# A change to a kernel

A Trainium2 kernel in Tile for eight cores. Each change is traced through the code before it is run; then its result is given, and at the end why.

## The inputs

From the reference program:

~~~python
D_MODEL = 1024
BATCH = 1
SEQ = 1024
DEPTH = 2
GRID_W = 64
HEAD_DIM = 64
BLOCK = 128
A_HEADS = 8
A_KV = 2
B_HEADS = 8
B_KV = 2
WINDOW = 128
C_HEADS = 16
NA_ROWS = 8
NA_COLS = 16
MEM_LEN = 256
M_HEADS = 4
M_HEAD_DIM = 128
MEM_W = M_HEADS * M_HEAD_DIM
REL_BUCKETS = 32
REL_MAX_DIST = 128
ROPE_THETA = 10000.0
EPS = 1e-6
MIX_EVEN = A_HEADS * HEAD_DIM + B_HEADS * HEAD_DIM + MEM_W
MIX_ODD = C_HEADS * HEAD_DIM + MEM_W
SPLIT_EVEN = [A_HEADS * HEAD_DIM, A_KV * HEAD_DIM, A_KV * HEAD_DIM,
              B_HEADS * HEAD_DIM, B_KV * HEAD_DIM, B_KV * HEAD_DIM,
              MEM_W, MIX_EVEN]
SPLIT_ODD = [C_HEADS * HEAD_DIM, C_HEADS * HEAD_DIM, C_HEADS * HEAD_DIM,
             MEM_W, MIX_ODD]
IN_EVEN = sum(SPLIT_EVEN)
IN_ODD = sum(SPLIT_ODD)
N_EVEN = (DEPTH + 1) // 2
N_ODD = DEPTH // 2
kernel_name = "hybrid_grid_encoder_block"
_drawn_inputs = setup_float32
def setup_float32(seed: int = 0) -> dict:
    key = jax.random.key(0)
    ks = jax.random.split(key, 16)
    f32 = jnp.float32
    nrm = lambda k, shp: jax.random.normal(k, shp, dtype=f32)
    return {
        "x": nrm(ks[0], (BATCH, SEQ, D_MODEL)),
        "mem": nrm(ks[1], (BATCH, MEM_LEN, D_MODEL)),
        "norm_gain": 1.0 + 0.05 * nrm(ks[2], (DEPTH, D_MODEL)),
        "mem_norm_gain": 1.0 + 0.05 * nrm(ks[3], (D_MODEL,)),
        "w_in_even": nrm(ks[4], (N_EVEN, D_MODEL, IN_EVEN)) * D_MODEL ** -0.5,
        "w_out_even": nrm(ks[5], (N_EVEN, MIX_EVEN, D_MODEL)) * MIX_EVEN ** -0.5,
        "q_norm_a": 1.0 + 0.05 * nrm(ks[6], (N_EVEN, HEAD_DIM)),
        "k_norm_a": 1.0 + 0.05 * nrm(ks[7], (N_EVEN, HEAD_DIM)),
        "sink_b": 0.5 * nrm(ks[8], (N_EVEN, B_HEADS)),
        "rel_bias": 0.5 * nrm(ks[9], (REL_BUCKETS, B_HEADS)),
        "w_in_odd": nrm(ks[10], (N_ODD, D_MODEL, IN_ODD)) * D_MODEL ** -0.5,
        "w_out_odd": nrm(ks[11], (N_ODD, MIX_ODD, D_MODEL)) * MIX_ODD ** -0.5,
        "rpb_c": 0.5 * nrm(ks[12], (N_ODD, C_HEADS, 2 * NA_ROWS - 1, 2 * NA_COLS - 1)),
        "w_mem_kv": nrm(ks[13], (DEPTH, D_MODEL, 2 * MEM_W)) * D_MODEL ** -0.5,
        "final_norm_gain": 1.0 + 0.05 * nrm(ks[14], (D_MODEL,)),
    }
def setup_float32(seed=0):
    import zlib
    import numpy as np
    out = dict(_drawn_inputs(seed))
    spreads = {}
    factors = {'norm_gain': 5.645,
     'mem_norm_gain': 8.0,
     'q_norm_a': 8.0,
     'k_norm_a': 8.0,
     'sink_b': 8.0,
     'rel_bias': 3.356}
    for name, (base, spread) in spreads.items():
        noise = np.random.default_rng([zlib.crc32(name.encode()), seed]).standard_normal(out[name].shape)
        drawn = base * np.exp(spread * noise) if base else spread * noise
        out[name] = __import__('jax').numpy.asarray(drawn.astype(out[name].dtype))
    for name, factor in factors.items():
        out[name] = (out[name] * factor).astype(out[name].dtype)
    return out
def setup_inputs():
    return {k: jnp.asarray(v).astype(jnp.bfloat16) for k, v in setup_float32(0).items()}
~~~

## The kernel

This version passes the check below. Parts that the changes do not touch are left out, as marked.

~~~python
from collections import deque
import numpy as np
from concourse import bass, mybir
BF = mybir.dt.bfloat16
F16 = mybir.dt.float16
F32 = mybir.dt.float32
AF = mybir.ActivationFunctionType
ALU = mybir.AluOpType
AX = mybir.AxisListType
EPS = 1e-6
NEG = -1.0e9
GROUPS = [list(range(8))]
# ... lines 13 to 42 left out
    for half in range(2):
# ... lines 44 to 53 left out
def kernel(tc, ins, outs):
# ... lines 55 to 62 left out
    d_id = nc.inline_tensor(np.eye(128, dtype=np.float16), name="ident")
# ... lines 64 to 69 left out
    with ExitStack() as st:
# ... lines 71 to 76 left out
        st.enter_context(tc.manual_schedule(engines={E.PE, E.Activation, E.DVE}))
# ... lines 78 to 82 left out
        def T(shape, dt, name):
            return cp.tile(shape, dt, name=name, tag=shared.get(name, name))
        def W(shape, dt, name, bufs=None, tag=None):
            kw = {} if bufs is None else {"bufs": bufs}
            return wk.tile(shape, dt, name=name, tag=tag or name, **kw)
        def accp():
            return pG.tile([128, 512], F32, name="acc", tag="G")
        def sps():
            return pS.tile([128, 1024], F32, name="S", tag="S")
        def tps():
            return pG.tile([128, 1024], F16, name="PT", tag="G")
        held = []
        def ld(**kw):
            d = nc.sync.dma_start(**kw)
            for b in held:
                after(d, b)
            return d
# ... lines 100 to 107 left out
        xt = T([128, 1024], BF, "xt")
        ld(out=xt[:], in_=ins["x"][0])
        gains = T([1, 4, 1024], BF, "gains")
        ld(out=gains[:, 0:2, :], in_=ins["norm_gain"][:, :].rearrange("(o a) d -> o a d", o=1))
        ident = T([128, 128], F16, "ident")
        ld(out=ident[:], in_=d_id[:])
        wkv = T([128, 8, 512], BF, "wkv")
        ld(out=wkv[:, :, 0:256], in_=we[:, :, 512:768])
        rope = T([128, 128], F32, "rope")
        ld(out=rope[:], in_=d_rope[bass.ds(pid * 128, 128), :])
        gqk = T([128, 2, 64], BF, "gqk")
        ld(out=gqk[:, 1, :], in_=ins["k_norm_a"][0].partition_broadcast(128))
        ld(out=wkv[:, :, 256:512], in_=we[:, :, 1280:1536])
        ld(out=gqk[:, 0, :], in_=ins["q_norm_a"][0].partition_broadcast(128))
        ld(out=gains[:, 2, :], in_=ins["mem_norm_gain"][:].rearrange("(o d) -> o d", o=1))
        ld(out=gains[:, 3, :], in_=ins["final_norm_gain"][:].rearrange("(o d) -> o d", o=1))
        wqa = T([128, 8, 512], BF, "wqa")
        ld(out=wqa[:], in_=we[:, :, 0:512])
        memt = T([128, 2, 1024], BF, "memt")
        ld(out=memt[:], in_=ins["mem"][0].rearrange("(j p) d -> p j d", p=128))
        relb = T([33, 8], BF, "relb")
        nc.vector.memset(relb[32:33, :], 1.0)
        ld(out=relb[0:32, :], in_=ins["rel_bias"][:, :])
        ohb = T([33, 512], BF, "ohb")
        ld(out=ohb[:], in_=d_oh[:])
        wm = T([128, 2, 8, 128], BF, "wm")
# ... lines 134 to 136 left out
        wqb = T([128, 8, 512], BF, "wqb")
        wqm = [T([128, 8, 512], BF, "wqm0")]
# ... lines 139 to 141 left out
        wg0 = T([128, 3, 8, 512], BF, "wg0")
        wout = [T([128, 12, 1024], BF, "wout0")]
        def load_wg(i):
            ld(out=wg0[:, i], in_=we[:, :, 2048 + 512 * i : 2560 + 512 * i])
        def load_wout(l, order=(0, 1, 2)):
            src = ins["w_out_even" if l == 0 else "w_out_odd"][0].rearrange("(k p) n -> p k n", p=128)
            for i in order:
                ld(out=wout[l][:, 4 * i : 4 * i + 4, :], in_=src[:, 4 * i : 4 * i + 4, :])
        ones = T([1, 128], BF, "ones")
        nc.vector.memset(ones[:], 32.0)
        mhalf = T([128, 8], F32, "mhalf")
        nc.gpsimd.memset(mhalf[:], -0.5)
        gb = [T([128, 1024], BF, f"gb{i}") for i in range(4)]
# ... lines 155 to 163 left out
        def rope_gain(dst, gi, sc):
# ... lines 165 to 167 left out
            for a in range(2):
                v = lambda ap: ap.rearrange("p (h a i) -> p h a i", h=2, a=2)
                last = nc.vector.scalar_tensor_tensor(
# ... lines 171 to 178 left out
        def rsqrt_sum(ss, n, width):
            r = W([128, width], F32, f"rt{width}")
            nc.gpsimd.tensor_scalar(r[:], ss, n * EPS, None, op0=ALU.add)
            nc.gpsimd.tensor_tensor(r[:], r[:], mhalf[:, 0:width], op=ALU.pow)
            return r
        def norm_rows(src, gain, dst):
            ss = W([128, 1], F32, "nss")
            junk = W([128, 1024], BF, "njunk", bufs=1)
            nc.scalar.activation(junk[:], src, AF.Square, accum_out=ss[:])
            r = rsqrt_sum(ss[:], 1024, 1)
            for n in range(2):
                c = slice(512 * n, 512 * n + 512)
# ... lines 191 to 210 stand in the diff
                for k in range(4 * n, 4 * n + 4):
                    nc.tensor.transpose(pt[:, 128 * k : 128 * k + 128], src[:, 128 * k : 128 * k + 128], ident[:])
                v = pt[:, 512 * n : 512 * n + 512].rearrange("p (k t) -> p k t", k=4)
                (nc.vector.tensor_copy if n == 0 else nc.scalar.copy)(dst[:, 4 * n : 4 * n + 4], v)
        def proj(hT, w):
# ... lines 216 to 223 left out
        warm = T([128, 512], BF, "warm")
        nc.gpsimd.memset(warm[:], 0.0)
        pw = accp()
        for i in range(4):
            nc.tensor.matmul(pw[:], lhsT=warm[:, 0:128], rhs=warm[:], start=True, stop=True)
        hT0 = T([128, 8, 128], F16, "hT0")
# ... lines 230 to 251 left out
        ps = accp()
# ... lines 253 to 273 left out
        pt = tps()
# ... lines 275 to 286 left out
        def headpair_view(t):
            return t[:].rearrange("p (t g d) -> p g t d", t=4, g=2)
        def transpose4(src, dst):
            pt = tps()
            for j in range(4):
                nc.tensor.transpose(pt[:, 128 * j : 128 * j + 128], src[:, 128 * j : 128 * j + 128], ident[:])
# ... lines 293 to 302 stand in the diff
        nc.vector.tensor_tensor(
# ... lines 304 to 323 stand in the diff
        biasB = T([128, 8, 385], BF, "biasB")
        held.append(hold)
        load_wg(0)
# ... lines 327 to 335 stand in the diff
        load_wg(1)
        load_wout(0, (0, 2, 1))
        nc.gpsimd.tensor_copy(biasB[:, :, 384], sinkb[:])
        nc.gpsimd.tensor_scalar(biasB[:, :, 0:128], biasB[:, :, 0:128], edg[:, 0:1], None, op0=ALU.add)
        nc.gpsimd.tensor_scalar(biasB[:, :, 256:384], biasB[:, :, 256:384], edg[:, 1:2], None, op0=ALU.add)
# ... lines 341 to 348 left out
        ld(out=tdr[:].rearrange("h r c -> (h r) c"), in_=tz[:])
        wgm1 = T([128, 8, 512], BF, "wgm1")
        wqm.append(T([128, 8, 512], BF, "wqm1"))
        ld(out=wqm[1][:], in_=wo_[:, :, 3072:3584])
        ld(out=tdr[:, 4:19, 16:47], in_=ins["rpb_c"][0, bass.ds(pid * 2, 2), :, :])
        ld(out=wgm1[:], in_=wo_[:, :, 4608:5120])
# ... lines 355 to 368 left out
        ld(out=cmask[:], in_=d_cm[:])
# ... lines 370 to 375 left out
        for h in range(2):
            bc = biasC[:, h].rearrange("p u a y b -> p (u a y b)")
            nc.gpsimd.tensor_tensor(bc, bc, cmask[:], op=ALU.add)
        load_qkvg(2)
# ... lines 380 to 439 stand in the diff
                nc.tensor.transpose(d.pt[:, 128 * j : 128 * j + 128], chunk(j), ident[:])
            d.PTs = W([128, 1024], F16, "PTs", bufs=3)
        def pv(dst, PTs, j0, n, vchunk):
            for j in range(n):
                nc.tensor.matmul(
                    dst, lhsT=PTs[:, 128 * (j0 + j) : 128 * (j0 + j) + 128], rhs=vchunk(j),
                    start=(j == 0), stop=(j == n - 1),
                )
        def recip(dn, n):
            rd = W([128, n], F32, f"rd{n}", bufs=4)
            nc.vector.reciprocal(rd[:], dn)
            return rd
        def gated(dst, acc, rd, gate):
# ... lines 453 to 459 stand in the diff
                d.nm = W([128, d.heads], F32, f"nm{d.heads}", bufs=4)
                v = d.S[:].rearrange("p (h k) -> p h k", h=d.heads)[:, :, 0 : d.keys]
                nc.vector.tensor_reduce(d.nm[:], v, axis=AX.X, op=ALU.max, negate=True)
            def ex(d):
                d.dn = W([128, d.heads], F32, f"dn{d.heads}", bufs=4)
# ... lines 465 to 473 left out
            def tr(d):
                transposes(d, d.chunk, sum(d.split) // 128)
            def ev_v(d):
                if d.split[0]:
                    nc.vector.tensor_copy(d.PTs[:, 0 : d.split[0]], d.pt[:, 0 : d.split[0]])
            def ev_s(d):
                a, b = d.split[0], sum(d.split)
                if b > a:
                    nc.scalar.copy(d.PTs[:, a:b], d.pt[:, a:b])
            def pv(d):
                d.acc = accp()
                n = sum(d.split) // 128 // d.heads
                for h in range(d.heads):
                    pv(d.acc[:, d.dv * h : d.dv * h + d.dv], d.PTs, n * h, n, lambda j: d.val(h, j))
            def fin(d):
                rd = recip(d.dn[:], d.heads)
                for h in range(d.heads):
                    y, gate = d.dest(h)
                    gated(y, d.acc[:, d.dv * h : d.dv * h + d.dv], rd[:, h : h + 1], gate)
        y0 = T([128, 1536], F16, "y0")
        gs0 = T([128, 1536], F16, "gs0")
        qbT = T([128, 4, 128], F16, "qbT")
        class ItemA(Item):
            fin_needs = ("gate0",)
            def __init__(d, h):
                d.h, d.g, d.t = h, h // 4, h % 4
            def score(d):
                d.S = sps()
                p = slice(64 * d.g, 64 * d.g + 64)
                for j in range(2):
                    nc.tensor.matmul(
                        d.S[:, 512 * j : 512 * j + 512], lhsT=qaT[p, d.t, :], rhs=every[p, 1 + 4 * j : 5 + 4 * j, 0:128],
                        start=True, stop=True,
                    )
            def val(d, h, j):
                return every[:, 1 + j, 128 + 64 * d.g : 192 + 64 * d.g]
            def dest(d, h):
                c = slice(64 * d.h, 64 * d.h + 64)
                return y0[:, c], gs0[:, c]
# ... lines 513 to 518 stand in the diff
                d.S = sps()
                for g in range(2):
                    p = slice(64 * g, 64 * g + 64)
# ... lines 522 to 532 left out
                return vwin[:, j, 64 * g : 64 * g + 64]
            def dest(d, g):
                o = 512 + 64 * (4 * g + d.t)
# ... lines 536 to 541 stand in the diff
                d.S = sps()
                for h in range(4):
                    nc.tensor.matmul(
                        d.S[:, 256 * h : 256 * h + 256], lhsT=d.qmT[:, h, :],
                        rhs=mall[:, h, 256 * d.l : 256 * d.l + 256], start=True, stop=True,
                    )
            def val(d, h, j):
                return mvs[d.l][:, j, 128 * h : 128 * h + 128]
# ... lines 550 to 673 stand in the diff
        with tc.collective(replica_groups=GROUPS, shared_outs=[hall[:]], sems=1) as cc:
            (recv,) = cc.sems
            cc.remote_dma_broadcast_einops(
                hall[:].rearrange("p r k t -> p r (k t)"), hT1[:].rearrange("p k t -> p (k t)"),
# ... lines 678 to 680 left out
        gsm = T([128, 512], F16, "gsm")
        ym = T([128, 512], F16, "ym")
# ... lines 683 to 693 stand in the diff
        c0s = (0, 8, 24, 32)
        vs = T([128, 4, 4, 128], F16, "vs")
# ... lines 696 to 754 stand in the diff
        class ItemC(Item):
            heads, keys = 2, 384
# ... lines 757 to 764 stand in the diff
                    p = slice(64 * h, 64 * h + 64)
                    nc.tensor.matmul(
                        d.S[:, 512 * h : 512 * h + 384],
                        lhsT=qTc[p, d.half, d.s, :],
# ... lines 769 to 773 left out
            def mx(d):
# ... lines 775 to 783 left out
            def ex(d):
                d.dn = W([128, 2], F32, "dn2", bufs=4)
                d.P = W([128, 1024], F16, "P", bufs=3)
                for h in range(2):
                    nc.scalar.activation(
# ... lines 789 to 797 stand in the diff
                rd = recip(d.dn[:], 2)
                nc.vector.tensor_tensor(
                    yts[d.half][:, d.s].rearrange("p (g d) -> p g d", g=2),
                    d.acc[:, 0:128].rearrange("p (g d) -> p g d", g=2),
# ... lines 802 to 823 stand in the diff
        fill("v0", projT_steps(2, 0, post_v))
        fill("v1", projT_steps(2, 1, post_v))
        fill("vs", vs_steps())
# ... lines 827 to 843 stand in the diff
            cc.remote_dma_broadcast_einops(
                yTr[:], yTc[:].rearrange("p (s t) -> p s t", s=8), remote_sem=recv, rearrange="R p S f -> S p R f"
# ... lines 846 to 862 stand in the diff
            cc.remote_dma_broadcast_einops(oall[:], ob[:], remote_sem=recv, repeat="R p f -> S p R f")
            cc.wait_inc(recv, 16, acquire=[oall[:]])
        nc.sync.dma_start(out=out[0].rearrange("(r p) d -> p r d", p=128), in_=oall[:])
~~~

## The check

Each version is built for the chip and then run in the instruction-level simulator with its race detector on. The run must end, and the outputs must be finite and agree with the reference within bounds. A version can fail by a data race, a semaphore race, a deadlock, NaN or inf, wrong values, a read of memory that it has not written, or a refusal by the build. The simulator fills memory that was never written with NaN and refuses most reads of bytes that still belong to an earlier tile. Tile gives a tile its slot at its first write; tiles of one tag take their slots in the order in which the code first writes them, while other ready work may be reordered; a deadlock over slots is found when the kernel is built. The race detector takes semaphore waits and drains, with what follows from them, as order. Queue order serves between TensorE's matmuls and transposes, except in the row-tile case below; on another engine it does not order a compute instruction's write after an earlier compute instruction's read, whatever the distance. It also counts as data races, when nothing orders them, two engines on one PSUM bank and 32-partition quadrant, reads included; two matmuls from different row tiles of one tiling mode into one bank and quadrant; and two Pool instructions in which different Q7 cores both read or both write the same 16 partitions, the cores being counted from each operand's start partition. A wait on an engine's compute instruction covers its earlier compute instructions. Most reads of SBUF or PSUM bytes last written under another tensor's name are refused, padding included.

## Change 1, to the kernel above

~~~diff
--- before.py
+++ after.py
@@ -191,20 +191,24 @@
                 nc.vector.scalar_tensor_tensor(
                     out=dst[:, c], in0=src[:, c], scalar=r[:], in1=gain[:, c], op0=ALU.mult, op1=ALU.mult
                 )
-        def norm_halves(src, gain, dst):
+        def norm_halves(src, gain, dst, nm):
             ss = W([128, 2], F32, "nss2")
             junk = W([128, 1024], BF, "njunk", bufs=1)
             for n in range(2):
                 c = slice(512 * n, 512 * n + 512)
                 nc.scalar.activation(junk[:, c], src[:, c], AF.Square, accum_out=ss[:, n : n + 1])
+            half = W([128, 512], F32, "nhalf", bufs=1, tag="th")
+            nc.gpsimd.tensor_tensor(half[:], src[:, 0:512], gain[:, 0:512], op=ALU.mult)
             st_ = W([128, 1], F32, "nst")
-            nc.vector.tensor_tensor(st_[:], ss[:, 0:1], ss[:, 1:2], op=ALU.add)
-            r = rsqrt_sum(st_[:], 1024, 1)
-            for n in range(2):
-                c = slice(512 * n, 512 * n + 512)
-                nc.vector.scalar_tensor_tensor(
-                    out=dst[:, c], in0=src[:, c], scalar=r[:], in1=gain[:, c], op0=ALU.mult, op1=ALU.mult
-                )
+            nc.vector.scalar_tensor_tensor(
+                out=st_[:], in0=ss[:, 0:1], scalar=1024 * EPS, in1=ss[:, 1:2], op0=ALU.add, op1=ALU.add
+            )
+            r = W([128, 1], F32, "rt1")
+            nc.gpsimd.tensor_tensor(r[:], st_[:], mhalf[:, 0:1], op=ALU.pow)
+            nc.scalar.activation(dst[:, 0:512], half[:], AF.Copy, scale=r[:])
+            nc.vector.scalar_tensor_tensor(
+                out=dst[:, 512:1024], in0=src[:, 512:1024], scalar=r[:], in1=gain[:, 512:1024], op0=ALU.mult, op1=ALU.mult
+            )
         def transpose8(src, dst):
             pt = tps()
             for n in range(2):
@@ -293,10 +297,13 @@
             nc.vector.tensor_copy(dst, pt[:, 0:512].rearrange("p (t q) -> p t q", t=4))
         hold = rope_gain(cgq, 0, 1.0)
         ps = proj(hT0, wqa)
+        qa_ps = ps
         qa = T([128, 512], F16, "qa")
         sq8 = W([128, 8, 64], F32, "sq8", bufs=1, tag="th")
         nc.scalar.activation(sq8[:].rearrange("p h d -> p (h d)"), ps[:], AF.Square)
         ss8 = W([128, 8], F32, "ss8", bufs=1)
+        mgs = T([128, 2, 1024], F32, "mgs")
+        nc.vector.tensor_tensor(mgs[:, 0, :], memt[:, 0, :], gb[2][:], op=ALU.mult)
         nc.vector.reduce_sum(ss8[:], sq8[:], axis=AX.X)
         r = rsqrt_sum(ss8[:], 64, 8)
         t = rope_of(ps[:], 8, cgq, nc.vector.tensor_tensor)
@@ -304,20 +311,19 @@
             headpair_view(qa), t[:].rearrange("p (g t) d -> p g t d", g=2),
             r[:].rearrange("p (g t) -> p g t", g=2).unsqueeze(3).to_broadcast([128, 2, 4, 64]), op=ALU.mult,
         )
-        memn = T([128, 2, 1024], F16, "memn")
-        mgs = T([128, 2, 1024], F32, "mgs")
-        for j in range(2):
-            ss = W([128, 1], F32, "nss")
-            junk = W([128, 1024], BF, "njunk", bufs=1)
-            nc.scalar.activation(junk[:], memt[:, j, :], AF.Square, accum_out=ss[:])
-            r = rsqrt_sum(ss[:], 1024, 1)
-            mg = mgs[:, j, :]
-            nc.gpsimd.tensor_tensor(mg, memt[:, j, :], gb[2][:], op=ALU.mult)
-            nc.scalar.activation(memn[:, j, :], mg, AF.Copy, scale=r[:])
         ps = accp()
         nc.tensor.matmul(ps[0:8, :], lhsT=relb[:], rhs=ohb[:], start=True, stop=True)
         fb = T([8, 512], BF, "fb")
         nc.scalar.copy(fb[:], ps[0:8, :])
+        memn = T([128, 2, 1024], F16, "memn")
+        mss = W([128, 2], F32, "mss", bufs=1)
+        for j in range(2):
+            junk = W([128, 1024], BF, "njunk", bufs=1)
+            nc.scalar.activation(junk[:], memt[:, j, :], AF.Square, accum_out=mss[:, j : j + 1])
+        mg1 = nc.gpsimd.tensor_tensor(mgs[:, 1, :], memt[:, 1, :], gb[2][:], op=ALU.mult)
+        mr = rsqrt_sum(mss[:], 1024, 2)
+        for j in range(2):
+            nc.scalar.activation(memn[:, j, :], mgs[:, j, :], AF.Copy, scale=mr[:, j : j + 1])
         qaT = T([128, 4, 128], F16, "qaT")
         transpose4(qa, qaT[:])
         fbd = dr.tile([8, 512], BF, name="fbd")
@@ -327,9 +333,9 @@
         load_wm(1)
         ld(out=fbd[:], in_=fb[:])
         ld(out=wqm[0][:], in_=we[:, :, 1536:2048])
+        ld(out=biasB[:, :, 0:384], in_=bass.AP(fbd[:].tensor, 0, [[1, 128], [512, 8], [1, 384]]))
         load_wg(2)
         ld(out=wqb[:], in_=we[:, :, 768:1280])
-        ld(out=biasB[:, :, 0:384], in_=bass.AP(fbd[:].tensor, 0, [[1, 128], [512, 8], [1, 384]]))
         ld(out=edg[:], in_=d_edge[bass.ds(pid * 128, 128), :])
         ld(out=sinkb[:], in_=ins["sink_b"][0].partition_broadcast(128))
         ld(out=flip[:], in_=d_flip[:])
@@ -380,60 +386,162 @@
         load_qkvg(3)
         wout.append(T([128, 12, 1024], BF, "wout1"))
         held.clear()
-        fills, done = deque(), set()
-        def pump(us):
-            while fills and us > 0:
-                name, gen = fills[0]
-                try:
-                    c = next(gen)
-                except StopIteration:
-                    done.add(name)
-                    fills.popleft()
+        clk = {"pe": 28.5, "dve": 28.5, "act": 28.5}
+        posts = {"pe": deque(), "dve": deque(), "act": deque()}
+        fills, done = [], {}
+        def run(e, cost, ready, fn):
+            while posts[e] and posts[e][0][1] <= max(clk[e], ready - 0.05):
+                run_post(e)
+            clk[e] = max(clk[e], ready) + cost
+            fn()
+            return clk[e]
+        def run_post(e):
+            cost, ready, fn, f = posts[e].popleft()
+            clk[e] = max(clk[e], ready) + cost
+            fn()
+            advance(f, clk[e])
+        def advance(f, t):
+            try:
+                f["req"] = f["gen"].send(t)
+            except StopIteration:
+                done[f["name"]] = t
+                fills.remove(f)
+                return
+            if f["req"][0] == "wait":
+                settle(f)
+            elif f["req"][0] != "pe":
+                e, cost, ready, fn = f["req"]
+                posts[e].append((cost, ready, fn, f))
+                f["req"] = None
+        def settle(f):
+            names = f["req"][1]
+            if all(n in done for n in names):
+                advance(f, max(done[n] for n in names))
+                return True
+            return False
+        def fill(name, gen):
+            f = {"name": name, "gen": gen, "req": None, "on": False}
+            fills.append(f)
+            advance(f, None)
+        def fill_step():
+            active = 0
+            for f in fills:
+                if f["req"] is None or f["on"]:
+                    active += 1
+            for f in list(fills):
+                if f["req"] is None or f not in fills:
                     continue
-                if c is None:
+                if f["req"][0] == "wait" and not (settle(f) and f in fills and f["req"] and f["req"][0] == "pe"):
+                    continue
+                if not f["on"] and active >= 2:
                     break
-                us -= c
+                e, cost, ready, fn = f["req"]
+                if ready <= clk["pe"] + 0.1:
+                    f["on"] = True
+                    clk["pe"] = max(clk["pe"], ready) + cost
+                    fn()
+                    advance(f, clk["pe"])
+                    return True
+            return False
+        def pe(cost, ready, fn):
+            while clk["pe"] + 0.15 < ready and fill_step():
+                pass
+            return run("pe", cost, ready, fn)
         def ensure(*names):
             for name in names:
                 while name not in done:
-                    pump(0.01)
-        def fill(name, gen):
-            fills.append((name, gen))
-        def proj_steps(hT, w, post):
-            ps = accp()
-            for k in range(8):
-                nc.tensor.matmul(ps[:], lhsT=hT[:, k, :], rhs=w[:, k, :], start=(k == 0), stop=(k == 7))
-                yield 0.25
-            yield None
-            post(ps)
-            yield 0.0
-        def transpose4_steps(src, dst, eng):
-            pt = tps()
-            for j in range(4):
-                nc.tensor.transpose(pt[:, 128 * j : 128 * j + 128], src[:, 128 * j : 128 * j + 128], ident[:])
-                yield 0.066
-            yield None
-            evac_on(eng, dst, pt[:, 0:512].rearrange("p (t q) -> p t q", t=4))
-            yield 0.0
+                    f = next(f for f in fills if f["name"] == name)
+                    if f["req"] is not None and f["req"][0] == "wait":
+                        ensure(*f["req"][1])
+                        settle(f)
+                    elif f["req"] is None:
+                        for e in posts:
+                            while any(p[3] is f for p in posts[e]):
+                                run_post(e)
+                    else:
+                        e, cost, ready, fn = f["req"]
+                        while clk["pe"] + 0.15 < ready and fill_step():
+                            pass
+                        if f["req"] is not None and f in fills and f["req"][3] is fn:
+                            f["on"] = True
+                            clk["pe"] = max(clk["pe"], ready) + cost
+                            fn()
+                            advance(f, clk["pe"])
+            return max([done[n] for n in names], default=0.0)
+        def flush():
+            for _ in range(100000):
+                if not fills and not any(posts.values()):
+                    return
+                if not fill_step():
+                    if any(posts.values()):
+                        run_post(next(e for e in posts if posts[e]))
+                    else:
+                        clk["pe"] += 0.1
+        def warm_pe(n):
+            pw = accp()
+            for _ in range(n):
+                nc.tensor.matmul(pw[:], lhsT=warm[:, 0:128], rhs=warm[:], start=True, stop=True)
+            clk["pe"] += 0.25 * n
+        def mm_steps(n, ready, mm, cost=0.25):
+            st = {}
+            def one(k):
+                if k == 0:
+                    st["ps"] = accp()
+                mm(st["ps"], k)
+            t = ready
+            for k in range(n):
+                t = yield ("pe", cost, ready, lambda: one(k))
+            return st["ps"], t + 0.2
+        def proj_steps(hT, w, ready):
+            return mm_steps(
+                8, ready,
+                lambda ps, k: nc.tensor.matmul(ps[:], lhsT=hT[:, k, :], rhs=w[:, k, :], start=(k == 0), stop=(k == 7)),
+            )
         def evac_on(eng, dst, src):
-            if eng == "v":
+            if eng == "dve":
                 nc.vector.tensor_copy(dst, src)
             else:
                 nc.scalar.copy(dst, src)
-        def gate_steps(hT, w, dst):
-            ps = accp()
-            for k in range(8):
-                nc.tensor.matmul(ps[:], lhsT=hT[:, k, :], rhs=w[:, k, :], start=(k == 0), stop=(k == 7))
-                yield 0.25
-            yield None
+        def transpose_steps(srcs, ready, evacs):
+            st = {}
+            def one(j):
+                if j == 0:
+                    st["pt"] = tps()
+                nc.tensor.transpose(st["pt"][:, 128 * j : 128 * j + 128], srcs[j], ident[:])
+            t = ready
+            for j in range(len(srcs)):
+                t = yield ("pe", 0.066, ready, lambda: one(j))
+            t += 0.2
+            end = t
+            for e, cost, fn in evacs:
+                end = max(end, (yield (e, cost, t, lambda: fn(st["pt"]))))
+            return end + 0.1
+        def transpose4_steps(src, dst, eng, ready):
+            return transpose_steps(
+                [src[:, 128 * j : 128 * j + 128] for j in range(4)], ready,
+                [(eng, 0.33 if eng == "dve" else 0.48,
+                  lambda pt: evac_on(eng, dst, pt[:, 0:512].rearrange("p (t q) -> p t q", t=4)))],
+            )
+        def gate_post(ps, t, dst):
             th = W([128, 512], F32, "th", bufs=1)
-            nc.scalar.activation(th[:], ps[:], AF.Tanh, scale=0.5)
-            yield None
-            nc.vector.scalar_tensor_tensor(out=dst, in0=th[:], scalar=1.0, in1=ps[:], op0=ALU.add, op1=ALU.mult)
-            yield 0.0
-        def query_steps(hT, w, q, view, scale, qT):
-            yield from proj_steps(hT, w, lambda ps: nc.scalar.mul(view(q), *((ps[:].rearrange("p (g t d) -> p g t d", g=2, t=4) if view is headpair_view else ps[:]), scale)))
-            yield from transpose4_steps(q, qT, "v")
+            t = yield ("act", 0.48, t, lambda: nc.scalar.activation(th[:], ps[:], AF.Tanh, scale=0.5))
+            yield (
+                "dve", 0.6, t + 0.13,
+                lambda: nc.vector.scalar_tensor_tensor(
+                    out=dst, in0=th[:], scalar=1.0, in1=ps[:], op0=ALU.add, op1=ALU.mult
+                ),
+            )
+        def gate_steps(hT, w, dst, ready):
+            ps, t = yield from proj_steps(hT, w, ready)
+            yield from gate_post(ps, t, dst)
+        def query_steps(hT, w, q, pairs, scale, qT, ready):
+            ps, t = yield from proj_steps(hT, w, ready)
+            if pairs:
+                fn = lambda: nc.scalar.mul(headpair_view(q), ps[:].rearrange("p (g t d) -> p g t d", g=2, t=4), scale)
+            else:
+                fn = lambda: nc.scalar.mul(q[:], ps[:], scale)
+            t = yield ("act", 0.48, t, fn)
+            yield from transpose4_steps(q, qT, "dve", t + 0.1)
         def transposes(d, chunk, n):
             d.pt = tps()
             for j in range(n):
@@ -453,7 +561,8 @@
             nc.vector.scalar_tensor_tensor(out=dst, in0=acc, scalar=rd, in1=gate, op0=ALU.mult, op1=ALU.mult)
         class Item:
             heads, keys, dv, split = 1, 1024, 64, (384, 640)
-            needs, fin_needs = (), ()
+            needs, fin_needs, pv_needs = (), (), ()
+            c_score, c_mx, c_ex, c_tr, c_evv, c_evs, c_pv, c_fin = 0.55, 1.13, 1.09, 0.55, 0.27, 0.58, 0.28, 0.4
             def score(d):
                 d.S = sps()
             def mx(d):
@@ -513,6 +622,7 @@
         class ItemB(Item):
             heads, keys, split = 2, 385, (384, 384)
             needs, fin_needs = ("qb",), ("gate1",)
+            c_score, c_mx, c_ex, c_tr, c_evv, c_evs, c_pv, c_fin = 0.82, 0.87, 1.12, 0.4, 0.27, 0.37, 0.2, 0.6
             def __init__(d, t):
                 d.t = t
             def score(d):
@@ -536,6 +646,7 @@
                 return y0[:, o : o + 64], gs0[:, o : o + 64]
         class ItemM(Item):
             heads, keys, dv, split = 4, 256, 128, (512, 512)
+            c_score, c_mx, c_ex, c_tr, c_evv, c_evs, c_pv, c_fin = 0.53, 1.13, 1.8, 0.53, 0.33, 0.48, 0.53, 1.3
             def __init__(d, l, qmT, y, gate, yoff, needs=(), fin_needs=()):
                 d.l, d.qmT, d.y, d.gate, d.yoff, d.needs, d.fin_needs = l, qmT, y, gate, yoff, needs, fin_needs
             def score(d):
@@ -550,124 +661,133 @@
             def dest(d, h):
                 o = d.yoff + 128 * h
                 return d.y[:, o : o + 128], d.gate[:, o : o + 128]
-        def pipeline(items, quota, hooks={}):
+        def pipeline(items, hooks={}, slots=2, early_release=False):
             n = len(items)
+            free = [0.0, 0.0]
             for k in range(-3, n + 1):
                 at = lambda j: items[j] if 0 <= j < n else None
-                if at(k):
-                    at(k).tr()
-                if at(k + 1):
-                    at(k + 1).ex()
-                if at(k + 2):
-                    at(k + 2).mx()
-                if at(k):
-                    at(k).ev_v()
-                if at(k - 1):
-                    at(k - 1).pv()
-                if at(k):
-                    at(k).ev_s()
-                if at(k - 1):
-                    ensure(*at(k - 1).fin_needs)
-                    at(k - 1).fin()
+                a = at(k + 1)
+                if a:
+                    a.t_ex = run("act", a.c_ex, a.t_mx + 0.13, a.ex)
+                a = at(k + 2)
+                if a:
+                    a.t_mx = run("dve", a.c_mx, a.t_score + 0.2, a.mx)
+                a = at(k)
+                if a:
+                    t = pe(a.c_tr, a.t_ex + 0.1, a.tr) + 0.2
+                    a.t_pt = max(
+                        run("dve", a.c_evv, t, a.ev_v) if a.c_evv else t, run("act", a.c_evs, t, a.ev_s) if a.c_evs else t
+                    )
+                a = at(k - 1)
+                if a:
+                    t = ensure(*a.pv_needs)
+                    t = pe(a.c_pv, max(t, a.t_pt + 0.1), a.pv) + 0.2
+                    t = max(t, ensure(*a.fin_needs) + 0.1)
+                    a.t_fin = run("dve", a.c_fin, t, a.fin)
                 for f in hooks.get(k, ()):
                     f()
-                pump(quota)
-                if at(k + 3):
-                    ensure(*at(k + 3).needs)
-                    at(k + 3).score()
+                a = at(k + 3)
+                if a:
+                    t = ensure(*a.needs)
+                    b = at(k + 1)
+                    if b:
+                        t = max(t, (b.t_mx if early_release else b.t_ex) + 0.1)
+                    a.t_score = pe(a.c_score, t, a.score)
         memT = T([128, 8, 256], F16, "memT")
         mpay = T([128, 512], F16, "mpay")
         mall = T([128, 8, 512], F16, "mall")
         mvs = [T([128, 2, 512], F16, "mv0"), T([128, 2, 512], F16, "mv1")]
+        mem_end = []
         def mem_steps():
+            t = 30.0
             for j in range(2):
-                pt = tps()
-                for k in range(8):
-                    nc.tensor.transpose(pt[:, 128 * k : 128 * k + 128], memn[:, j, 128 * k : 128 * k + 128], ident[:])
-                    yield 0.066
-                yield None
-                for n, e in ((0, "v"), (1, "s")):
-                    evac_on(
+                t = yield from transpose_steps(
+                    [memn[:, j, 128 * k : 128 * k + 128] for k in range(8)], 28.5 + j,
+                    [(e, c, lambda pt: evac_on(
                         e, memT[:, 4 * n : 4 * n + 4, 128 * j : 128 * j + 128],
                         pt[:, 512 * n : 512 * n + 512].rearrange("p (k t) -> p k t", k=4),
-                    )
+                    )) for n, e, c in ((0, "dve", 0.33), (1, "act", 0.48))],
+                )
             for l in range(2):
-                ps = accp()
-                for k in range(8):
-                    nc.tensor.matmul(ps[:, 0:256], lhsT=wm[:, l, k, :], rhs=memT[:, k, :], start=(k == 0), stop=(k == 7))
-                    yield 0.13
-                yield None
-                nc.scalar.copy(mpay[:, 256 * l : 256 * l + 256], ps[:, 0:256])
+                ps, t = yield from mm_steps(
+                    8, max(t, 30.5),
+                    lambda ps, k: nc.tensor.matmul(
+                        ps[:, 0:256], lhsT=wm[:, l, k, :], rhs=memT[:, k, :], start=(k == 0), stop=(k == 7)
+                    ), 0.13,
+                )
+                t = yield ("act", 0.27, t, lambda: nc.scalar.copy(mpay[:, 256 * l : 256 * l + 256], ps[:, 0:256]))
             with tc.collective(replica_groups=GROUPS, shared_outs=[mall[:]], sems=1) as cc:
                 (recv,) = cc.sems
                 cc.remote_dma_broadcast_einops(mall[:], mpay[:], remote_sem=recv, repeat="R p f -> S p R f")
                 cc.wait_inc(recv, 16, acquire=[mall[:]])
-            yield 0.0
+            mem_end.append(t + 10.0)
         def mv_steps(l):
-            pt = tps()
-            for j in range(2):
-                for h in range(4):
-                    nc.tensor.transpose(
-                        pt[:, 512 * j + 128 * h : 512 * j + 128 * h + 128],
-                        mall[:, 4 + h, 256 * l + 128 * j : 256 * l + 128 * j + 128],
-                        ident[:],
-                    )
-                    yield 0.066
-            yield None
-            for j, e in ((0, "v"), (1, "s")):
-                if e == "v":
-                    nc.vector.tensor_scalar(mvs[l][:, j], pt[:, 512 * j : 512 * j + 512], 0.5, None, op0=ALU.mult)
-                else:
-                    nc.scalar.mul(mvs[l][:, j], pt[:, 512 * j : 512 * j + 512], 0.5)
-            yield 0.0
+            yield ("wait", ("mall",))
+            fns = {
+                "dve": lambda pt: nc.vector.tensor_scalar(mvs[l][:, 0], pt[:, 0:512], 0.5, None, op0=ALU.mult),
+                "act": lambda pt: nc.scalar.mul(mvs[l][:, 1], pt[:, 512:1024], 0.5),
+            }
+            yield from transpose_steps(
+                [mall[:, 4 + h, 256 * l + 128 * j : 256 * l + 128 * j + 128] for j in range(2) for h in range(4)],
+                mem_end[0], [("dve", 0.33, fns["dve"]), ("act", 0.48, fns["act"])],
+            )
         def gain_steps(i):
             for n in range(2):
-                ps = accp()
-                nc.tensor.matmul(ps[:], lhsT=ones[:], rhs=gains[:, i, 512 * n : 512 * n + 512], start=True, stop=True)
-                yield 0.25
-                yield None
-                nc.scalar.copy(gb[i][:, 512 * n : 512 * n + 512], ps[:])
-            yield 0.0
+                ps, t = yield from mm_steps(
+                    1, 28.0,
+                    lambda ps, k: nc.tensor.matmul(
+                        ps[:], lhsT=ones[:], rhs=gains[:, i, 512 * n : 512 * n + 512], start=True, stop=True
+                    ),
+                )
+                yield ("act", 0.48, t, lambda: nc.scalar.copy(gb[i][:, 512 * n : 512 * n + 512], ps[:]))
         yT0 = T([128, 12, 128], F16, "yT0")
         x1 = T([128, 1024], F32, "x1")
         x1_done = []
-        def out_steps(src, ks):
+        def add_x1(ps, src, c):
+            x1_done.insert(0, nc.vector.tensor_tensor(x1[:, c], ps[:], src[:, c], op=ALU.add))
+        def out_steps(src, ks, ready):
             for n in range(2):
                 c = slice(512 * n, 512 * n + 512)
-                ps = accp()
-                for i, k in enumerate(ks):
-                    nc.tensor.matmul(
-                        ps[:], lhsT=yT0[:, k, :], rhs=wout[0][:, k, c], start=(i == 0), stop=(i == len(ks) - 1)
-                    )
-                    yield 0.25
-                yield None
-                x1_done.insert(0, nc.vector.tensor_tensor(x1[:, c], ps[:], src[:, c], op=ALU.add))
-            yield 0.0
+                ps, t = yield from mm_steps(
+                    len(ks), ready,
+                    lambda ps, i: nc.tensor.matmul(
+                        ps[:], lhsT=yT0[:, ks[i], :], rhs=wout[0][:, ks[i], c], start=(i == 0), stop=(i == len(ks) - 1)
+                    ),
+                )
+                t = yield ("dve", 0.6, t, lambda: add_x1(ps, src, c))
         qb = T([128, 512], F16, "qb")
         qm0 = W([128, 512], F16, "qm")
         qmT0 = W([128, 4, 128], F16, "qmT")
-        plain = lambda t: t[:]
+        fill("gate0", gate_steps(hT0, wg0[:, 0], gs0[:, 0:512], 28.7))
         fill("gain3", gain_steps(3))
-        fill("gate0", gate_steps(hT0, wg0[:, 0], gs0[:, 0:512]))
-        fill("mem", mem_steps())
-        fill("qm", query_steps(hT0, wqm[0], qm0, plain, 128.0**-0.5, qmT0[:]))
-        fill("gate2", gate_steps(hT0, wg0[:, 2], gs0[:, 1024:1536]))
-        fill("qb", query_steps(hT0, wqb, qb, headpair_view, 0.125, qbT[:]))
+        fill("mall", mem_steps())
+        fill("qm", query_steps(hT0, wqm[0], qm0, False, 128.0**-0.5, qmT0[:], 33.4))
+        fill("gate2", gate_steps(hT0, wg0[:, 2], gs0[:, 1024:1536], 39.0))
+        fill("qb", query_steps(hT0, wqb, qb, True, 0.125, qbT[:], 42.2))
         fill("mv0", mv_steps(0))
-        fill("gate1", gate_steps(hT0, wg0[:, 1], gs0[:, 512:1024]))
-        fill("mv1", mv_steps(1))
+        fill("gate1", gate_steps(hT0, wg0[:, 1], gs0[:, 512:1024], 45.5))
+        item_m0 = ItemM(0, qmT0, y0, gs0, 1024, ("mall", "qm", "mv0"), ("gate2",))
+        items = [ItemA(h) for h in range(8)] + [item_m0] + [ItemB(t) for t in range(4)]
         def queue_am():
-            fill("yTa", transpose4_steps(y0[:, 0:512], yT0[:, 0:4, :], "s"))
-            fill("yTm0", transpose4_steps(y0[:, 1024:1536], yT0[:, 8:12, :], "s"))
-            fill("out_am", out_steps(xt, (0, 1, 2, 3, 8, 9, 10, 11)))
-        item_m0 = ItemM(0, qmT0, y0, gs0, 1024, ("mem", "qm", "mv0"), ("gate2",))
-        items = [ItemA(h) for h in range(8)] + [item_m0] + [ItemB(t) for t in range(4)]
-        pipeline(items, 0.75, {10: (queue_am,)})
-        fill("yTb", transpose4_steps(y0[:, 512:1024], yT0[:, 4:8, :], "v"))
-        fill("out_b", out_steps(x1, (4, 5, 6, 7)))
+            fill("yTa", transpose4_steps(y0[:, 0:512], yT0[:, 0:4, :], "act", items[7].t_fin + 0.1))
+            fill("yTm0", transpose4_steps(y0[:, 1024:1536], yT0[:, 8:12, :], "act", item_m0.t_fin + 0.1))
+            def chain():
+                yield ("wait", ("yTa", "yTm0"))
+                yield from out_steps(xt, (0, 1, 2, 3, 8, 9, 10, 11), max(done["yTa"], done["yTm0"], 54.7))
+            fill("out_am", chain())
+            fill("mv1", mv_steps(1))
+        pipeline(items, {9: (queue_am,)})
+        ensure("out_am")
+        t = items[-1].t_fin + 0.1
+        def last():
+            t_ = yield from transpose4_steps(y0[:, 512:1024], yT0[:, 4:8, :], "dve", t)
+            yield from out_steps(x1, (4, 5, 6, 7), t_)
+        fill("out_b", last())
         ensure("out_b")
+        flush()
+        warm_pe(10)
         h1 = T([128, 1024], F16, "h1")
-        norm_halves(x1[:], gb[1][:], h1[:])
+        norm_halves(x1[:], gb[1][:], h1[:], "g1")
         hT1 = T([128, 8, 128], F16, "hT1")
         transpose8(h1, hT1[:])
         hall = T([128, 8, 8, 128], F16, "hall")
@@ -683,11 +803,12 @@
         yTm = T([128, 4, 128], F16, "yTm")
         qm1 = W([128, 512], F16, "qm")
         qmT1 = W([128, 4, 128], F16, "qmT")
-        fill("qm1", query_steps(hT1, wqm[1], qm1, plain, 128.0**-0.5, qmT1[:]))
-        fill("gm1", gate_steps(hT1, wgm1, gsm[:]))
-        pipeline([ItemM(1, qmT1, ym, gsm, 0, ("qm1",), ("gm1",))], 2.2)
-        fill("yTm", transpose4_steps(ym, yTm[:], "v"))
-        ensure("yTm")
+        t0 = max(clk.values())
+        for e in clk:
+            clk[e] = t0
+        t_hall = t0 + 8.2
+        fill("qm1", query_steps(hT1, wqm[1], qm1, False, 128.0**-0.5, qmT1[:], t0))
+        fill("gm1", gate_steps(hT1, wgm1, gsm[:], t0))
         qTc = T([128, 2, 4, 128], F16, "qTc")
         kTc = T([128, 1024], F16, "kTc")
         gTc = T([128, 1024], F16, "gTc")
@@ -696,59 +817,50 @@
         vT = T([128, 4, 512], F16, "vT")
         hold_k = []
         def projT_steps(j, half, post):
-            ps = accp()
-            for k in range(8):
-                nc.tensor.matmul(
+            ps, t = yield from mm_steps(
+                8, t_hall,
+                lambda ps, k: nc.tensor.matmul(
                     ps[:], lhsT=wqkvg[:, k, j, :], rhs=hall[:, 4 * half : 4 * half + 4, k, :],
                     start=(k == 0), stop=(k == 7),
-                )
-                yield 0.25
-            yield None
-            yield from post(ps, half)
-        def post_k(ps, half):
-            hold_k.append(
-                (nc.scalar.copy if half else nc.vector.tensor_copy)(kTc[:, 512 * half : 512 * half + 512], ps[:])
-            )
-            yield 0.0
-        def post_q(ps, half):
-            nc.scalar.mul(
-                qTc[:, half].rearrange("p s (r c) -> p r s c", c=16),
-                ps[:].rearrange("p (r s c) -> p r s c", r=8, s=4)[:, ::-1, :, ::-1],
-                0.125,
-            )
-            yield 0.0
-        def post_v(ps, half):
+                ),
+            )
+            yield from post(ps, half, t)
+        def post_k(ps, half, t):
+            def fn():
+                hold_k.append(
+                    (nc.scalar.copy if half else nc.vector.tensor_copy)(kTc[:, 512 * half : 512 * half + 512], ps[:])
+                )
+            yield ("act" if half else "dve", 0.5 if half else 0.6, t, fn)
+        def post_q(ps, half, t):
+            yield (
+                "act", 0.48, t,
+                lambda: nc.scalar.mul(
+                    qTc[:, half].rearrange("p s (r c) -> p r s c", c=16),
+                    ps[:].rearrange("p (r s c) -> p r s c", r=8, s=4)[:, ::-1, :, ::-1],
+                    0.125,
+                ),
+            )
+        def post_v(ps, half, t):
             pvw = ps[:].rearrange("p (r c) -> p r c", c=64)
             for s in range(4):
                 dst = vT[:, s, 256 * half : 256 * half + 256].rearrange("p (r c) -> p r c", c=32)
+                src = pvw[:, :, c0s[s] : c0s[s] + 32]
                 if s % 2:
-                    nc.scalar.mul(dst, pvw[:, :, c0s[s] : c0s[s] + 32], 0.5)
+                    yield ("act", 0.27, t, lambda: nc.scalar.mul(dst, src, 0.5))
                 else:
-                    nc.vector.tensor_scalar(dst, pvw[:, :, c0s[s] : c0s[s] + 32], 0.5, None, op0=ALU.mult)
-                if s == 1:
-                    yield None
-            yield 0.0
-        def post_g(ps, half):
-            th = W([128, 512], F32, "th", bufs=1)
-            nc.scalar.activation(th[:], ps[:], AF.Tanh, scale=0.5)
-            yield None
-            nc.vector.scalar_tensor_tensor(
-                out=gTc[:, 512 * half : 512 * half + 512], in0=th[:], scalar=1.0, in1=ps[:], op0=ALU.add, op1=ALU.mult
-            )
-            yield 0.0
+                    yield ("dve", 0.33, t, lambda: nc.vector.tensor_scalar(dst, src, 0.5, None, op0=ALU.mult))
+        def post_g(ps, half, t):
+            yield from gate_post(ps, t, gTc[:, 512 * half : 512 * half + 512])
         def vs_steps():
+            yield ("wait", ("v0", "v1"))
             for s2 in range(2):
-                pt = tps()
-                for j in range(8):
-                    s, rc = 2 * s2 + j // 4, j % 4
-                    nc.tensor.transpose(pt[:, 128 * j : 128 * j + 128], vT[:, s, 128 * rc : 128 * rc + 128], ident[:])
-                    yield 0.066
-                yield None
-                for n, e in ((0, "v"), (1, "s")):
-                    evac_on(
+                yield from transpose_steps(
+                    [vT[:, 2 * s2 + j // 4, 128 * (j % 4) : 128 * (j % 4) + 128] for j in range(8)],
+                    max(done["v0"], done["v1"]) + 0.1,
+                    [(e, c, lambda pt: evac_on(
                         e, vs[:, 2 * s2 + n].rearrange("p r c -> p (r c)"), pt[:, 512 * n : 512 * n + 512]
-                    )
-            yield 0.0
+                    )) for n, e, c in ((0, "dve", 0.33), (1, "act", 0.48))],
+                )
         sbr = T([128, 3, 2, 384], F32, "sbr")
         yts = [W([128, 4, 128], F16, "yt"), W([128, 4, 128], F16, "yt")]
         yTc = T([128, 1024], F16, "yTc")
@@ -757,8 +869,10 @@
             def __init__(d, half, s):
                 d.half, d.s = half, s
                 d.split = (0, 768) if s % 2 else (768, 0)
-                d.needs = (("k1", "q1") if half else ("k1", "q0"))
-                d.fin_needs = ("vs",)
+                d.needs = ("k0", "k1", "q1") if half else ("k0", "k1", "q0")
+                d.c_score, d.c_mx, d.c_ex, d.c_tr, d.c_pv, d.c_fin = 0.3, 0.97, 1.2, 0.5, 0.2, 0.3
+                d.c_evv, d.c_evs = (0.0, 0.69) if s % 2 else (0.47, 0.0)
+                d.pv_needs = ("vs",)
             def score(d):
                 d.S = sps()
                 for h in range(2):
@@ -789,9 +903,6 @@
                         d.P[:, 384 * h : 384 * h + 384], d.sb[:, h], AF.Exp, bias=d.nm[:, h : h + 1], scale=-1.0,
                         accum_out=d.dn[:, h : h + 1],
                     )
-            def pv(d):
-                ensure("vs")
-                Item.pv(d)
             def val(d, h, j):
                 return vs[:, d.s, d.half + j, 64 * h : 64 * h + 64]
             def fin(d):
@@ -802,22 +913,20 @@
                     rd[:].unsqueeze(2).to_broadcast([128, 2, 64]),
                     op=ALU.mult,
                 )
-        def finish_c(half):
-            pt = tps()
-            for s in range(4):
-                nc.tensor.transpose(pt[:, 128 * s : 128 * s + 128], yts[half][:, s, :], ident[:])
-                yield 0.066
-            yield None
+        def finish_c(half, ready):
             vw = lambda ap: ap[:, 512 * half : 512 * half + 512].rearrange("p (r s c) -> p s r c", r=8, s=4)
-            for s2 in range(2):
+            def part(s2):
                 c = slice(2 * s2, 2 * s2 + 2)
-                nc.vector.tensor_tensor(
+                return lambda pt: nc.vector.tensor_tensor(
                     vw(yTc[:])[:, c],
                     pt[:, 0:512].rearrange("p (s r c) -> p s r c", s=4, r=8)[:, c, ::-1, ::-1],
                     vw(gTc[:])[:, c],
                     op=ALU.mult,
                 )
-            yield 0.0
+            ensure(f"g{half}")
+            yield from transpose_steps(
+                [yts[half][:, s, :] for s in range(4)], ready, [("dve", 0.2, part(0)), ("dve", 0.2, part(1))]
+            )
         fill("k0", projT_steps(1, 0, post_k))
         fill("k1", projT_steps(1, 1, post_k))
         fill("q0", projT_steps(0, 0, post_q))
@@ -827,17 +936,21 @@
         fill("q1", projT_steps(0, 1, post_q))
         fill("g0", projT_steps(3, 0, post_g))
         fill("g1", projT_steps(3, 1, post_g))
+        item_m1 = ItemM(1, qmT1, ym, gsm, 0, ("qm1",), ("gm1",))
+        pipeline([item_m1])
+        fill("yTm", transpose4_steps(ym, yTm[:], "act", item_m1.t_fin + 0.1))
         ensure("k0")
         held.append(hold_k[0])
         load_wout(1, (2, 0, 1))
         held.clear()
+        citems = [ItemC(half, s) for half in range(2) for s in range(4)]
         pipeline(
-            [ItemC(half, s) for half in range(2) for s in range(4)], 1.0,
-            {5: (lambda: fill("fc0", finish_c(0)),)},
+            citems, {5: (lambda: fill("fc0", finish_c(0, citems[3].t_fin + 0.1)),)}, early_release=True
         )
-        ensure("fc0")
-        fill("fc1", finish_c(1))
+        ensure("fc0", "yTm")
+        fill("fc1", finish_c(1, citems[7].t_fin + 0.1))
         ensure("fc1")
+        flush()
         yTr = T([128, 8, 128], F16, "yTr")
         with tc.collective(replica_groups=GROUPS, shared_outs=[yTr[:]], sems=1) as cc:
             (recv,) = cc.sems
@@ -846,17 +959,19 @@
             )
             cc.wait_inc(recv, 16, acquire=[yTr[:]])
         x2 = T([128, 1024], F32, "x2")
-        for n in range(2):
-            ps = accp()
-            for i in range(12):
-                k = (8, 9, 10, 11, 0, 1, 2, 3, 4, 5, 6, 7)[i]
-                lh = yTm[:, k - 8, :] if k >= 8 else yTr[:, k, :]
-                nc.tensor.matmul(
-                    ps[:], lhsT=lh, rhs=wout[1][:, k, 512 * n : 512 * n + 512], start=(i == 0), stop=(i == 11)
-                )
-            nc.vector.tensor_tensor(x2[:, 512 * n : 512 * n + 512], ps[:], x1[:, 512 * n : 512 * n + 512], op=ALU.add)
+        px = [accp(), accp()]
+        for ks in ((8, 9, 10, 11), (0, 1, 2, 3, 4, 5, 6, 7)):
+            for n in range(2):
+                c = slice(512 * n, 512 * n + 512)
+                for k in ks:
+                    lh = yTm[:, k - 8, :] if k >= 8 else yTr[:, k, :]
+                    nc.tensor.matmul(px[n][:], lhsT=lh, rhs=wout[1][:, k, c], start=(k == 8), stop=(k == 7))
+                if ks[0] == 0:
+                    nc.vector.tensor_tensor(x2[:, c], px[n][:], x1[:, c], op=ALU.add)
+            if ks[0] == 8:
+                warm_pe(6)
         ob = T([128, 1024], BF, "ob")
-        norm_halves(x2[:], gb[3][:], ob[:])
+        norm_halves(x2[:], gb[3][:], ob[:], "g3")
         oall = T([128, 8, 1024], BF, "oall")
         with tc.collective(replica_groups=GROUPS, shared_outs=[oall[:]], sems=1) as cc:
             (recv,) = cc.sems
~~~

### Trace

1. Hunks in diff order.
- `norm_halves`: new parameter `nm`, a tile `half` on tag "th", the first half scaled on ScalarE, the second on VectorE.
- qa block: `mgs[:, 0]` moves to VectorE; `qa_ps` is an alias.
- `memn` moves after `fb`, with `mss` and a two-wide `rsqrt_sum`.
- The `biasB` load moves ahead of `load_wg(2)`.
- The fill machinery is rewritten: `clk`, `posts`, `run`, `run_post`, `advance`, `settle`, `fill_step`, `pe`, `ensure`, `flush`, `warm_pe`, and step generators built from lambdas.
- `Item` costs and `pv_needs`; `pipeline` reordered.
- `mem_steps`, `mv_steps`, `gain_steps`, `out_steps`, the fills, layer 1 projections, `vs_steps`, `finish_c` rewritten.
- The last projection uses two accumulators `px` and `warm_pe(6)`.

2. `norm_halves`. `half[:] = src*gain` runs on GpSimd with all operands in SBUF (x1 or x2, gb), so no PSUM access. `st_ = (ss0 + 1024*EPS) + ss1` equals the former sum plus n*EPS. `r` is [128,1], a pointer scalar for both engines. `dst` 0:512 and 512:1024 are both written. The value is unchanged. Shape [128,512] F32 matches the other "th" tiles, 2 KiB each.

3. `memn`. `mss[:, j : j + 1]` receives both sums; `rsqrt_sum(mss[:], 1024, 2)` uses `mhalf[:, 0:2]`, which the memset of `mhalf` covers. `mgs[:, 0]` and `mgs[:, 1]` are both written before the two scaled copies read them. `memn` is complete for j = 0 and 1.

4. `biasB`. Its load reads `fbd` after `ld(out=fbd[:], in_=fb[:])`, as printed two lines earlier. The Trainium skill says a dependent DMA needs the first one's completion semaphore; whether the raw `bass.AP` on `fbd` carries the dependency rests with the builder, and the order write-then-read in the code is kept. No claim beyond that.

5. Do lambdas in generators read variables that have moved on? `mm_steps` yields `lambda: one(k)`; `fn()` is called in `fill_step` or `ensure` before `advance`, so the generator is still suspended at the same k. `post_v` yields with `dst`, `src` of the current s, and `run_post` calls `fn()` before `advance(f, clk[e])`. `gain_steps` and `out_steps` are suspended in `yield from` with n unchanged. These close at the line `fn()` preceding `advance`.

6. Are the evacuation lists different? In `mem_steps`:
`[(e, c, lambda pt: evac_on(e, memT[:, 4 * n : 4 * n + 4, ...], pt[:, 512 * n : ...])) for n, e, c in ((0, "dve", 0.33), (1, "act", 0.48))]`.
This is a list comprehension, fully built before `transpose_steps` is entered. The lambdas take only `pt`; `n` and `e` are cells of the comprehension, shared by both lambdas. After the build the cells hold n = 1, e = "act".

7. Running it for j = 0. Eight transposes fill pt 0:1024. `transpose_steps` then loops `for e, cost, fn in evacs`. First trip: its own e is "dve", so the tuple goes to `posts["dve"]`; when run, `fn(st["pt"])` calls `evac_on("act", memT[:, 4:8, 0:128], pt[:, 512:1024])`, that is `nc.scalar.copy`. Second trip: e "act", and the second lambda makes the same call again, to the same destination. For j = 1 the destination is `memT[:, 4:8, 128:256]`, twice. `memT[:, 0:4, :]` gets no write. The old code called `evac_on` inside the loop body, so n = 0 was then in force.

8. Is `memT[:, 0:4]` written elsewhere? `memT` appears in the printed code only at its `T(...)`, in this evacuation, and as `rhs=memT[:, k, :]`. Created in this hunk's region, it is likely not written in the earlier left-out lines. So the first matmul of l = 0, k = 0, reads `memT[:, 0, :]`, 128 partitions by 256 fp16 values that nothing wrote. The slot has been taken by the write of chunks 4:8, so the read is of allocated but unwritten bytes, or of bytes that an earlier tile of a shared tag left. k = 0..3 are all like this, for l = 0 and 1.

9. `vs_steps` has the same form: `evac_on(e, vs[:, 2 * s2 + n]...)` in a list comprehension over (0, "dve"), (1, "act"). For s2 = 0 both calls write `vs[:, 1]`; for s2 = 1 both write `vs[:, 3]`. `vs[:, 0]` and `vs[:, 2]` are never written, and `ItemC.val` reads `vs[:, d.s, ...]` with s = 0 and 2. This is met much later than step 8.

10. Other lists. `transpose4_steps` binds `eng`, `dst` as parameters, one entry. `mv_steps` uses a dict with explicit columns, no loop variable. `finish_c` uses `part(s2)`, which binds c per call. The source lists are slices evaluated at once. None repeats step 6.

11. Could the build stop first? Slots of S: `score` of k+3 is emitted after `ex` of k+1 in the same trip, so its slot's reader precedes it. For tag "G", `fill_step` starts no new fill with two active, and the pipeline holds one pt and one acc; pG's `bufs` is in left-out lines. For "th" with one slot, gate0, gate2 and gate1 have start times 28.7, 39.0 and 45.5, far apart, and their VectorE step follows the tanh. A cycle is not shown by the printed lines.

12. `ensure`/`advance`: `settle` sends on only when all names are in `done`; `queue_am` runs at k = 9, after `fin` of item 8 set `t_fin`. `finish_c` calls `ensure` inside its own first `advance`, where its `req` is None and `fill_step` skips it. No endless loop is seen.

13. Final projection: px[0] and px[1] are separate G tiles, `start=(k == 8)` and `stop=(k == 7)` bracket each; the warm matmuls go to a third tile. These three PSUM tiles take a bank each, so the `first_mm` of one, which as the Trainium skill's PSUM page states clears bits over its own 2 KiB bank, leaves the others alone.

14. Weighing. The fault of steps 6 to 8 is certain on every schedule and comes early: the memory K/V projection reads half of `memT` unwritten. If nothing refused it, NaN would spread through `mpay` to every core, but the root and first event is the unwritten read. The `vs` fault is second. A slot deadlock is only possible. The forecast is a read of never-written memory.

Verdict before the run: it reads memory that it has not written, or goes out of bounds (chance of passing: 4 in 100).

### Result

The version read memory that it had not written, or went out of bounds.

~~~text
concourse.bass_interp.WorkerFailure: Worker process crashed during simulation: 1 (exit code 1), 2 (exit code 1), 3 (exit code 1), 4 (exit code 1), 5 (exit code 1), 6 (exit code 1), 7 (exit code 1), 8 (exit code 1)
Worker 1 raised RuntimeError: Attempt to read data for sbuf tensor memT_369 (id: 73) accessed memory that's uninitialized
(The other workers' errors are in this exception's `raised`, and on stderr.)
~~~

## Trying a fix

Steps 6 to 8 found this fault: the unwritten bytes of `memT_369` in worker 1's message are the half `memT[:, 0:4, :]`. Each lambda must hold its own `e` and `n`; binding them where the lambda is made does so. Step 9's list for `vs` needs the same.

~~~diff
--- before.py
+++ after.py
@@ -704,5 +704,5 @@
                 t = yield from transpose_steps(
                     [memn[:, j, 128 * k : 128 * k + 128] for k in range(8)], 28.5 + j,
-                    [(e, c, lambda pt: evac_on(
+                    [(e, c, lambda pt, e=e, n=n: evac_on(
                         e, memT[:, 4 * n : 4 * n + 4, 128 * j : 128 * j + 128],
                         pt[:, 512 * n : 512 * n + 512].rearrange("p (k t) -> p k t", k=4),
@@ -858,5 +858,5 @@
                     [vT[:, 2 * s2 + j // 4, 128 * (j % 4) : 128 * (j % 4) + 128] for j in range(8)],
                     max(done["v0"], done["v1"]) + 0.1,
-                    [(e, c, lambda pt: evac_on(
+                    [(e, c, lambda pt, e=e, n=n: evac_on(
                         e, vs[:, 2 * s2 + n].rearrange("p r c -> p (r c)"), pt[:, 512 * n : 512 * n + 512]
                     )) for n, e, c in ((0, "dve", 0.33), (1, "act", 0.48))],
~~~

Default arguments fix `e` and `n` per list entry, so VectorE writes `memT[:, 0:4]` and `vs[:, 0]`, `vs[:, 2]`, and ScalarE the other halves, as before the change. No tile or space is added. The failing version was already built, so its slots were satisfiable; moving copies back to VectorE shifts the queues and likely leaves that so. The remaining risk is a fault later in the run, in layer 1 or the last projection, that the early stop hid. Chance of passing: 86 in 100.

The patched version passed the check.

The run confirms that binding `e` and `n` in both lists is enough for the check; the patched version was not run on a chip. The patch cures the fault and gives up nothing of the change: it adds no tile, and no order or wait beyond those that Tile derives for the copies it puts back. No run tested the `vs` hunk alone, so its need rests on the code. The fault later in the run that the forecast feared did not show.

## Why change 1 failed

The rule is Python's own: a closure reads its loop variable when it is called, not when it is made, and a list comprehension has ended before `transpose_steps` calls anything from its list. That the unwritten half is then refused is a rule of the check. Before the change, `evac_on` was called directly inside its `for n, e` loop, while each `n` was current.

The fault would remain on a chip (not run): the matmuls of `k` = 0..3 would multiply whatever SBUF held.

The trace in hindsight. The forecast was right, by the right cause. Steps 6 to 8 decided it and hold. The message confirms the tensor and settles step 8's open choice between never-written bytes and an earlier tile's bytes.

Step 2's "The value is unchanged" holds only up to rounding: the first half is now multiplied by the gain before `r`, and `1024 * EPS` is added before the second sum.

Step 4 left the `fbd` dependency to the builder and step 11 left the "G" slot count to unseen lines; the patched version, which keeps both, passed the check, so neither fails it. Step 9's `vs` fault was not reached in the failing run, and the second hunk of the patch removes it.

To carry over. When a loop body is turned into deferred lambdas, check for each one which loop variables it captures and whether they still hold that trip's values when it is called. A lambda made in a list comprehension and called after the list is built sees the comprehension's own loop variables as the last trip left them, unless it bound them when it was made.
